# A change to a kernel

A Trainium2 kernel in Tile. Each change is traced through the code before it is run; then its result is given, and at the end why.

## The inputs

From the reference program:

~~~python
D_MODEL = 1024
BATCH = 1
SEQ = 256
DEPTH = 2
HEAD_DIM = 64
N_HEADS_A = 8
N_KV_A = 2
HPG_A = N_HEADS_A // N_KV_A
N_HEADS_B = 8
N_HEADS = N_HEADS_A + N_HEADS_B
WIDTH_A = N_HEADS_A * HEAD_DIM
WIDTH_B = N_HEADS_B * HEAD_DIM
MIX_WIDTH = WIDTH_A + WIDTH_B
KV_A = N_KV_A * HEAD_DIM
IN_SPLITS = (WIDTH_A, KV_A, KV_A, KV_A, KV_A, KV_A, KV_A, N_HEADS_A * 3, WIDTH_B, WIDTH_B, WIDTH_B)
IN_WIDTH = sum(IN_SPLITS)
CMP_LEN = 32
CMP_STRIDE = 16
CMP_HIDDEN = 256
SEL_BLOCK = 64
SEL_TOPK = 16
WIN_A = 512
NSA_QBLOCK = 64
DIL_PAIRS = ((128, 1), (512, 4), (2048, 16))
N_BUCKETS = 32
MAX_DISTANCE = 2048
D_FF = 2816
N_EXPERTS = 8
TOP_K = 2
D_FF_EXPERT = 3584
MOE_CHUNK = 256
RMS_EPS = 1e-6
NEG = -1e30
SCALE = HEAD_DIM ** -0.5
kernel_name = 'hymba_nsa_dilated_moe_trunk'
_drawn_inputs = setup_inputs
def setup_inputs(seed: int = 0) -> dict:
    key = jax.random.key(seed)
    k = jax.random.split(key, 24)
    n_dense = (DEPTH + 1) // 2
    n_moe = DEPTH // 2
    def nrm(kk, shape, scale):
        return jax.random.normal(kk, shape, jnp.float32) * scale
    def gain(kk, shape):
        return 1.0 + 0.02 * jax.random.normal(kk, shape, jnp.float32)
    return {
        'x': nrm(k[0], (BATCH, SEQ, D_MODEL), 1.0),
        'rel_bias': nrm(k[1], (N_BUCKETS, N_HEADS), 0.5),
        'attn_norm': gain(k[2], (DEPTH, D_MODEL)),
        'w_in': nrm(k[3], (DEPTH, D_MODEL, IN_WIDTH), D_MODEL ** -0.5),
        'nsa_q_norm': gain(k[4], (DEPTH, HEAD_DIM)),
        'nsa_k_norm': gain(k[5], (DEPTH, 3, HEAD_DIM)),
        'cmp_pos': nrm(k[6], (DEPTH, 2, CMP_LEN, HEAD_DIM), 0.1),
        'cmp_w1': nrm(k[7], (DEPTH, 2, CMP_LEN * HEAD_DIM, CMP_HIDDEN), (CMP_LEN * HEAD_DIM) ** -0.5),
        'cmp_b1': nrm(k[8], (DEPTH, 2, CMP_HIDDEN), 0.01),
        'cmp_w2': nrm(k[9], (DEPTH, 2, CMP_HIDDEN, HEAD_DIM), CMP_HIDDEN ** -0.5),
        'dil_q_norm': gain(k[10], (DEPTH, HEAD_DIM)),
        'dil_k_norm': gain(k[11], (DEPTH, HEAD_DIM)),
        'out_norm': gain(k[12], (DEPTH, MIX_WIDTH)),
        'w_out': nrm(k[13], (DEPTH, MIX_WIDTH, D_MODEL), MIX_WIDTH ** -0.5),
        'ffn_norm': gain(k[14], (DEPTH, D_MODEL)),
        'ffn_w_gate': nrm(k[15], (n_dense, D_MODEL, D_FF), D_MODEL ** -0.5),
        'ffn_w_up': nrm(k[16], (n_dense, D_MODEL, D_FF), D_MODEL ** -0.5),
        'ffn_w_down': nrm(k[17], (n_dense, D_FF, D_MODEL), D_FF ** -0.5),
        'router_w': nrm(k[18], (n_moe, D_MODEL, N_EXPERTS), D_MODEL ** -0.5),
        'exp_w_gate': nrm(k[19], (n_moe, N_EXPERTS, D_MODEL, D_FF_EXPERT), D_MODEL ** -0.5),
        'exp_w_up': nrm(k[20], (n_moe, N_EXPERTS, D_MODEL, D_FF_EXPERT), D_MODEL ** -0.5),
        'exp_w_down': nrm(k[21], (n_moe, N_EXPERTS, D_FF_EXPERT, D_MODEL), D_FF_EXPERT ** -0.5),
    }
def setup_inputs(seed=0):
    import zlib
    import numpy as np
    out = dict(_drawn_inputs(seed))
    spreads = {}
    factors = {'nsa_k_norm': 3.559, 'cmp_b1': 3.361, 'dil_q_norm': 2.712, 'dil_k_norm': 3.335}
    for name, (base, spread) in spreads.items():
        noise = np.random.default_rng([zlib.crc32(name.encode()), seed]).standard_normal(out[name].shape)
        drawn = base * np.exp(spread * noise) if base else spread * noise
        out[name] = jnp.asarray(drawn.astype(out[name].dtype))
    for name, factor in factors.items():
        out[name] = (out[name] * factor).astype(out[name].dtype)
    return out
~~~

## The kernel

This version passes the check below. Parts that the changes do not touch are left out, as marked.

~~~python
import math
from contextlib import ExitStack
import numpy as np
import concourse.bass as bass
import concourse.tile as tile
from concourse import mybir
from concourse._compat import with_exitstack
F32 = mybir.dt.float32
F32R = mybir.dt.float32r
BF16 = mybir.dt.bfloat16
I32 = mybir.dt.int32
U32 = mybir.dt.uint32
AF = mybir.ActivationFunctionType
ALU = mybir.AluOpType
AX = mybir.AxisListType
PSUM = bass.MemoryType.PSUM
DRAM = bass.MemoryType.DRAM
S = 256
NT = 2
D = 1024
KD = 8
L = 2
HD = 64
DFF = 2816
KFF = DFF // 128
NE = 8
FE = 3584
EPS = 1e-6
BIG = 1e30
NCMP = 15
W_A = 1304
GELU_C = math.sqrt(2.0 / math.pi)
C_ID, C_TRI, C_IOTA, C_BDM, C_VALID, C_END = 0, 128, 256, 386, 394, 396
R_AN, R_FN, R_ON, R_POS, R_B1, R_END = 0, 16, 32, 48, 112, 120
W1_AFTER = 0
MM, TR, ACC = 3, 2, 2
COMPRESS_FIRST = False
SQ = 2
PER = 1
N_RAW, N_PART, SPARE = 4, 5, 8
class Weights:
    def __init__(self, nc, specs, plain, raw_pool, part_pool, n_raw, n_part):
        self.nc, self.specs, self.plain = nc, specs, plain
        self.raw_pool, self.part_pool = raw_pool, part_pool
        self.n_raw, self.n_part = n_raw, n_part
        self.raw = {}
        self.spare = {}
        self.loaded = self.used = 0
    def load(self, upto):
        while self.loaded < min(upto, len(self.specs)):
            src, nk, w = self.specs[self.loaded]
            if self.loaded in self.spare:
                t = self.raw_pool.tile([128, 2048], F32, name="raw", tag=self.spare[self.loaded])
            else:
                t = self.raw_pool.tile([128, 2048], F32, name="raw", tag="raw", bufs=self.n_raw)
            self.nc.sync.dma_start(out=t[:, :nk * w].rearrange("p (k w) -> p k w", w=w), in_=src)
            self.raw[self.loaded] = t
            self.loaded += 1
    def take_raw(self, i):
        self.load(i + 1)
        _, nk, w = self.specs[i]
        return self.raw.pop(i)[:, :nk * w].rearrange("p (k w) -> p k w", w=w)
    def take(self):
        while self.used in self.plain:
            self.used += 1
        raw = self.take_raw(self.used)
        _, nk, w = self.specs[self.used]
        self.used += 1
        out = []
        step = max(1, 1024 // w // 2 * 2)
        for k in range(0, nk, step):
            m = min(step, nk - k)
            src = raw[:, k:k + m, :].rearrange("p k w -> p (k w)")
            hi = self.part_pool.tile([128, 1024], F32R, name="whi", tag="whi", bufs=self.n_part)
            lo = self.part_pool.tile([128, 1024], F32R, name="wlo", tag="wlo", bufs=self.n_part)
            self.nc.scalar.activation(hi[:, :m * w], src, AF.Copy)
            self.nc.vector.tensor_tensor(out=lo[:, :m * w], in0=src, in1=hi[:, :m * w].bitcast(F32), op=ALU.subtract)
            out += [(hi[:, i * w:(i + 1) * w], lo[:, i * w:(i + 1) * w]) for i in range(m)]
        return out
@with_exitstack
def trunk_kernel(ctx: ExitStack, tc: tile.TileContext, T: dict, out: bass.AP):
    nc = tc.nc
    pe, act, dve, pool, sp = nc.tensor, nc.scalar, nc.vector, nc.gpsimd, nc.sync
    const = ctx.enter_context(tc.tile_pool(name="const", bufs=1))
    main = ctx.enter_context(tc.tile_pool(name="main", bufs=1))
    ps = ctx.enter_context(tc.tile_pool(name="ps", bufs=2, space=PSUM))
    dram = ctx.enter_context(tc.tile_pool(name="dram", bufs=1, space=DRAM))
    def bank(tag, bufs, name):
        return ps.tile([128, 512], F32, name=name, tag=tag, bufs=bufs)
    def mm_bank(name):
        return bank("mm", MM, name)
    def tr_bank(name):
        return bank("tr", TR, name)
    def cmp_bank(name):
        return bank("cmp", 1, name)
    def acc_bank(name):
        return bank("acc", ACC, name)
    BANKS_A = (tr_bank,)
    BANKS_B = (tr_bank, cmp_bank)
    specs, plain, w1_at = [], set(), []
    def cols(w, k0, nk, c0, cw):
        specs.append((w[k0 * 128:(k0 + nk) * 128, c0:c0 + cw].rearrange("(k p) f -> p k f", p=128), nk, cw))
    def rows(w, r0, nk):
        specs.append((w[r0 * 128:(r0 + nk) * 128, :].rearrange("(k p) f -> p k f", p=128), nk, D))
    A_CHUNKS = [(512, 512), (1024, 280), (0, 512)]
    B_CHUNKS = [(512, 512), (0, 512), (1024, 512)]
    FFN_CHUNKS = [(c, min(512, DFF - c)) for c in range(0, DFF, 512)]
    MOE_CHUNKS = [(c, 512) for c in range(0, FE, 512)]
# ... lines 109 to 147 left out
    ws = Weights(nc, specs, plain, main, main, N_RAW, N_PART)
    ws.spare = {i: f"x{(i - first) % (N_RAW + SPARE) - N_RAW}" for i in range(first, len(specs))
                if (i - first) % (N_RAW + SPARE) >= N_RAW}
    h = [main.tile([128, D], F32, name=f"h{t}") for t in range(NT)]
    vec0 = const.tile([R_FN, 128], F32, name="vec0")
    sp.dma_start(out=vec0, in_=T["attn_norm"].rearrange("l (k p) -> (l k) p", p=128))
    cc = const.tile([128, C_END], F32, name="cc")
# ... lines 155 to 161 left out
    ident = cc[:, C_ID:C_ID + 128]
    tri = cc[:, C_TRI:C_TRI + 128]
    iota = cc[:, C_IOTA:C_IOTA + NE]
    slot = cc[:, C_IOTA + 1:C_IOTA + 129]
    bdm = cc[:, C_BDM:C_BDM + 8]
    valid = cc[:, C_VALID:C_VALID + 1]
    def columns(vec, name):
        n = vec.shape[0]
        b = tr_bank(name)
        pe.transpose(b[:, :n], vec, ident[:n, :n])
        v = const.tile([128, n], F32, name=name)
        act.activation(v, b[:, :n], AF.Copy)
        return v
    vectors = {R_AN: columns(vec0, "gv0")}
    def column(row, n=1):
        first = R_FN if row >= R_FN else R_AN
        return vectors[first][:, row - first:row - first + n]
    def gain(row, l, k):
        return column(row + l * KD + k)
    def late_constants():
        vec1 = const.tile([R_END - R_FN, 128], F32, name="vec1")
# ... lines 183 to 188 left out
        vec2 = const.tile([12, 2, HD], F32, name="vec2")
# ... lines 190 to 194 left out
        relb = const.tile([32, 16], F32, name="relb")
        pool.dma_start(out=relb, in_=T["rel_bias"])
        w2 = const.tile([128, L * 2, 2, HD], F32, name="w2")
        pool.dma_start(out=w2, in_=T["cmp_w2"].rearrange("l v (u p) d -> p (l v) u d", p=128))
        wr = const.tile([128, KD, NE], F32, name="wr")
# ... lines 200 to 202 left out
        hg = const.tile([128, 12], F32, name="hg")
        act.activation(hg, tv2[:, :12], AF.Copy)
        qg = const.tile([128, 12], F32, name="qg")
        dve.tensor_scalar(out=qg, in0=hg, scalar1=-(HD ** -0.5), scalar2=None, op0=ALU.mult)
        return hg, qg, relb, w2, wr
    ones = const.tile([128, 128], BF16, name="ones")
    dve.memset(ones, 1.0)
    before = const.tile([128, 128], BF16, name="before")
    dve.tensor_copy(before, tri)
    scr = dram.tile([16, 512], F32, name="scr")
    def bias_rows(apool):
        oh = apool.tile([32, 512], F32, name="oh", tag="ns", bufs=2)
        pool.dma_start(out=oh, in_=T["c_onehot"])
        cn = apool.tile([16, 512], F32, name="cn", tag="ns", bufs=2)
        pool.dma_start(out=cn, in_=T["c_neg"])
        b = tr_bank("bias")
        pe.matmul(b[0:16, :], relb, oh, start=True, stop=True)
        rv = apool.tile([16, 512], F32, name="rv", tag="pt", bufs=2)
        dve.scalar_tensor_tensor(out=rv, in0=b[0:16, :], scalar=-1.0, in1=cn, op0=ALU.mult, op1=ALU.add)
        sp.dma_start(out=scr, in_=rv)
    def rsqrt(ms, shape, name):
        y = main.tile(shape, F32, name=f"y_{name}", tag="rs_y_" + name, bufs=2)
        w = main.tile(shape, F32, name=f"w_{name}", tag="rs_w_" + name)
        ish = main.tile(shape, I32, name=f"i_{name}", tag="rs_i_" + name)
        dve.tensor_single_scalar(out=ish, in_=ms.bitcast(I32), scalar=1, op=ALU.logical_shift_right)
        dve.tensor_scalar(out=y.bitcast(I32), in0=ish, scalar1=-1.0, scalar2=float(0x5f3759df),
                          op0=ALU.mult, op1=ALU.add)
        for _ in range(3):
            dve.tensor_tensor(out=w, in0=y, in1=y, op=ALU.mult)
            dve.scalar_tensor_tensor(out=w, in0=w, scalar=-0.5, in1=ms, op0=ALU.mult, op1=ALU.mult)
            dve.scalar_tensor_tensor(out=y, in0=w, scalar=1.5, in1=y, op0=ALU.add, op1=ALU.mult)
        return y
    def mean_eps(ss, shape, n, name):
        ms = main.tile(shape, F32, name=f"ms_{name}", tag="rs_m_" + name, bufs=2)
        dve.tensor_scalar(out=ms, in0=ss, scalar1=1.0 / n, scalar2=EPS, op0=ALU.mult, op1=ALU.add)
        return ms
    def row_rstd(src, n, name):
        ss = main.tile([128, NT], F32, name="ss", tag="ss_" + name, bufs=2)
        for t in range(NT):
            junk = main.tile([128, D], BF16, name="junk", tag="junk")
            act.activation(junk[:, :n], src[t], AF.Square, accum_out=ss[:, t:t + 1])
        return rsqrt(mean_eps(ss, [128, NT], n, name), [128, NT], name)
    def split_psum(hi, lo, src, scale=None):
        if scale is None:
            act.activation(hi, src, AF.Copy)
            dve.tensor_tensor(out=lo, in0=src, in1=hi.bitcast(F32), op=ALU.subtract)
        else:
            act.activation(hi, src, AF.Copy, scale=scale)
            dve.scalar_tensor_tensor(out=lo, in0=src, scalar=scale, in1=hi.bitcast(F32),
                                     op0=ALU.mult, op1=ALU.subtract)
    def transpose_split(src, row, l, hi, lo, ks):
        for i in range(0, len(ks), 2):
            b = tr_bank("ut").rearrange("p (k t) -> p k t", k=2)
            for j in range(2):
                c = (i + j) * 128
                for t in range(NT):
                    pe.transpose(b[:, j, t * 128:(t + 1) * 128], src[t][:, c:c + 128], ident)
            for j in range(2):
                split_psum(hi[:, i + j, :], lo[:, i + j, :], b[:, j, :], gain(row, l, ks[i + j]))
    def lift(row, l, c0, cw, hi, lo):
        ks = range(c0 // 128, (c0 + cw) // 128)
        k = slice(ks[0], ks[-1] + 1)
        transpose_split([h[t][:, c0:c0 + cw] for t in range(NT)], row, l, hi[:, k, :], lo[:, k, :], ks)
    def turn_h(c0, cw, ht):
        for k in range(c0 // 128, (c0 + cw) // 128, 2):
            b = tr_bank("ut")
            for j in range(2):
                for t in range(NT):
                    pe.transpose(b[:, j * S + t * 128:j * S + (t + 1) * 128], h[t][:, (k + j) * 128:(k + j + 1) * 128],
                                 ident)
            dst = ht[:, k:k + 2, :].rearrange("p k t -> p (k t)")
            if k % 4:
                dve.tensor_copy(dst, b)
            else:
                act.activation(dst, b, AF.Copy)
    def residual(c0, cw, y, scale=None):
        for t in range(NT):
            f = h[t][:, c0:c0 + cw]
            if scale is None:
                dve.tensor_tensor(out=f, in0=y[t], in1=f, op=ALU.add)
            else:
                dve.scalar_tensor_tensor(out=f, in0=y[t], scalar=scale[:, t:t + 1], in1=f, op0=ALU.mult, op1=ALU.add)
    def parts():
        hi = main.tile([128, KD, S], F32R, name="uhi", tag="uhi")
        lo = main.tile([128, KD, S], F32R, name="ulo", tag="ulo")
        return hi, lo
    def column_groups(c, fine):
        return [(0, 256), (256, 256)] if fine and c == 1 else [(0, 512)]
    def out_banks(bank, cw):
        if cw == 512:
            return [bank("y") for _ in range(NT)]
        b = bank("y")
        return [b[:, t * cw:(t + 1) * cw] for t in range(NT)]
    def product3(dst, xh, xl, wh, wl, first, last):
        pe.matmul(dst, xh, wh, start=first, stop=False)
        pe.matmul(dst, xl, wh, start=False, stop=False)
        pe.matmul(dst, xh, wl, start=False, stop=last)
    def dense(dst, hi, lo, cw):
        for half in range(2):
            for k, (wh, wl) in enumerate(ws.take(), half * 4):
                for t in range(NT):
                    c = slice(t * 128, (t + 1) * 128)
                    product3(dst[t][:, :cw], hi[:, k, c], lo[:, k, c], wh, wl, k == 0, k == KD - 1)
    def attention(l, apool, hi, lo, following):
        ta = [main.tile([128, 4, 384], F32, name=f"ta{g}", tag=f"x{g}") for g in range(2)]
        tb = main.tile([128, 8, 256], F32, name="tb", tag="x3")
        xp = [apool.tile([128, 16, 2, 16], F32, name=f"xp{i}", tag=f"xp{i}") for i in range(2)]
        cp = [apool.tile([128, 8, 16], F32, name=f"cp{i}") for i in range(NT)]
# ... lines 311 to 318 left out
        def back_to_front(tbl, hd, x0, n, step=1):
            last = tbl.shape[-1] - 1 - x0
            return tbl[:, hd, last:(last - n * step if last >= n * step else None):-step]
        rs = row_rstd(h, D, "h")
        qv = main.tile([128, 2, NT, 512], F32, name="qv", tag="x7")
        qa, vb = qv[:, 0], qv[:, 1]
        pa = main.tile([128, NT, W_A - 512], F32, name="pa", tag="x6")
        pb = main.tile([128, NT, 1024], F32, name="pb", tag="x5")
        def project(c0, cw, off=0):
            dst = [mm_bank("pj") for _ in range(NT)]
            dense(dst, hi, lo, cw)
            return dst
        def evacuate(dst, pj, c0, cw):
            for t in range(NT):
                act.activation(pj[:, t, c0:c0 + cw], dst[t][:, :cw], AF.Copy, scale=rs[:, t:t + 1])
        def head_rstd(src, n, name, scale=None):
            ss = apool.tile([128, NT, n], F32, name="hss", tag="hss_" + name)
            for t in range(NT):
                sq = apool.tile([128, 512], F32, name="sq", tag="sq", bufs=SQ)
# ... lines 338 to 346 left out
            return r
        def norm_heads(dst, pj, c0, name, paired=False):
            r = head_rstd([[dst[t]] for t in range(NT)], 8, name, rs)
            for t in range(NT):
# ... lines 351 to 360 left out
        def norm_keys():
            k = [[pa[:, t, 256:384], pa[:, t, 512:640]] for t in range(NT)]
            r = head_rstd(k, 4, "ka")
            for t in range(NT):
                for i in range(2):
                    v = k[t][i].rearrange("p (n d) -> p n d", d=HD)
                    dve.tensor_tensor(out=v, in0=v, in1=r[:, t, 2 * i:2 * i + 2].unsqueeze(2)
                                      .to_broadcast([128, 2, HD]), op=ALU.mult)
        def heads_t(dst, pj, c0, n, scale):
            for i in range(0, n, 2):
                m = min(2, n - i)
# ... lines 372 to 381 left out
        def branch(units, t, scores, vpj, tbl, banks):
            J = 128 * (t + 1)
            x0 = 128 * (1 - t)
            nj = t + 1
            def front(u, k):
                b = banks[k % len(banks)]("sc")
                ns = apool.tile([128, 512], F32, name="ns", tag="ns", bufs=2)
                mn = apool.tile([128, 4], F32, name="mn", tag="mn", bufs=3)
                scores(b, u)
                for i, (hd, _, _, den) in enumerate(u):
                    c = slice(i * J, (i + 1) * J)
                    dve.tensor_tensor_reduce(ns[:, c], b[:, c], back_to_front(tbl[hd // 4], hd % 4, x0, J), 1.0, 3.0e38,
                                             ALU.add, ALU.min, mn[:, i:i + 1])
                    act.activation(ns[:, c], ns[:, c], AF.Exp, bias=mn[:, i:i + 1], scale=-1.0,
                                   accum_out=den[:, hd:hd + 1])
                return u, ns
            def back(ns, k):
                b = tr_bank("pT")
                for i in range(4):
                    pe.transpose(b[:, i * 128:(i + 1) * 128], ns[:, i * 128:(i + 1) * 128], ident)
                pt = apool.tile([128, 512], F32, name="pt", tag="pt", bufs=2)
                if k % 2:
                    act.activation(pt, b, AF.Copy)
                else:
                    dve.tensor_copy(pt, b)
                return pt
            def last(u, pt):
                for i, (hd, vc, o, _) in enumerate(u):
                    for j in range(nj):
                        c = (i * nj + j) * 128
                        pe.matmul(o[:, hd * HD:(hd + 1) * HD], pt[:, c:c + 128], vpj[:, j, vc:vc + HD], start=(j == 0), stop=(j == nj - 1))
# ... lines 413 to 415 left out
        oa = apool.tile([128, NT, 512], F32, name="oa", tag="o")
        g3 = apool.tile([128, NT, 8, 3], F32, name="g3")
        def combine(o, den, t, br):
            r = apool.tile([128, 8], F32, name="rd", tag="rd", bufs=2)
            dve.reciprocal(out=r, in_=den)
            cf = apool.tile([128, 8], F32, name="cf", tag="cf", bufs=2)
# ... lines 422 to 427 left out
            if br != 1:
                dst = main.tile([128, 512], F32, name="part", tag="junk")
# ... lines 430 to 433 left out
        def compress_load():
            kv = apool.tile([128, 4, 2, HD], F32, name="kv", tag="kv")
            for t in range(NT):
                for r in range(2):
                    act.dma_start(out=kv[t * 64:(t + 1) * 64, :, r, :],
                                  in_=pa[r::2, t, 0:256].rearrange("p (i d) -> p i d", d=HD))
            return kv
        def compress(kv):
# ... lines 442 to 463 left out
            hs = apool.tile([128, 128], F32, name="hs")
# ... lines 465 to 467 left out
            gelu = apool.tile([128, 4, 4, 32], F32, name="gelu", tag="xp0")
# ... lines 469 to 477 left out
            gr = apool.tile([128, 2, 2, 4, 16], F32, name="gr")
# ... lines 479 to 487 left out
            kc = apool.tile([32, 2, HD], F32, name="kc")
            act.activation(kc[:, 0, :], b3[0:32, 0:HD], AF.Copy, scale=0.5)
            bd = apool.tile([128, 8, HD], F32, name="bd", tag="kv")
            dve.tensor_tensor(out=bd, in0=b3[:, 64:64 + HD].unsqueeze(1).to_broadcast([128, 8, HD]),
                              in1=bdm.unsqueeze(2).to_broadcast([128, 8, HD]), op=ALU.mult)
            sq = apool.tile([32, HD], F32, name="ksq")
            ss = apool.tile([32, 1], F32, name="kss")
# ... lines 495 to 500 left out
            kct = apool.tile([128, 2, 16], F32, name="kct")
# ... lines 502 to 506 left out
        def compressed(t, qh, ql, kct, bd):
# ... lines 508 to 512 left out
            cs = apool.tile([128, 8, NCMP], F32, name="cs", tag="cs")
# ... lines 514 to 518 left out
            mn = apool.tile([128, 8], F32, name="cmn", tag="cmn")
# ... lines 520 to 522 left out
            den = apool.tile([128, 8], F32, name="cden", tag="cden")
# ... lines 524 to 526 left out
            ct = apool.tile([128, 128], F32, name="ct", tag="ct")
# ... lines 528 to 531 left out
        def group_a(dq):
            q = main.tile([128, 2, 4, S], F32R, name="qta", tag="x2")
            k = apool.tile([128, 2, 2, S], F32R, name="kta")
# ... lines 535 to 542 left out
            e3 = apool.tile([128, NT, 24], F32, name="e3")
# ... lines 544 to 546 left out
            for t in range(NT):
                J = 128 * (t + 1)
                o = [acc_bank(f"o{br}") for br in range(2)]
                den = [apool.tile([128, 8], F32, name=f"den{br}", tag="den", bufs=4) for br in range(2)]
                def scores(b, u):
                    for i in range(0, len(u), 2):
                        g, qi = divmod(u[i][0], 4)
                        p = slice(g * 64, g * 64 + 64)
                        c = slice(t * 128, (t + 1) * 128)
                        product3(b[:, i * J:(i + 2) * J].rearrange("p (b j) -> p b j", b=2), qh[p, qi, c], ql[p, qi, c],
                                 kh[p, :, 0:J], kl[p, :, 0:J], True, True)
# ... lines 558 to 567 left out
        def group_b(ob):
            qkt = main.tile([128, 8, S], F32, name="qktb", tag="x4")
# ... lines 570 to 572 left out
            for t in range(NT):
                J = 128 * (t + 1)
                n = 4 // (t + 1)
                o = acc_bank("o")
                den = apool.tile([128, 8], F32, name="den", tag="den", bufs=4)
                def scores(b, u):
                    for i, (hd, _, _, _) in enumerate(u):
                        qi, r = divmod(hd, 2)
                        p = slice(r * 64, r * 64 + 64)
                        pe.matmul(b[:, i * J:(i + 1) * J], qt[p, qi, t * 128:(t + 1) * 128], kt[p, qi, 0:J],
                                  start=True, stop=True)
# ... lines 584 to 586 left out
                rd = apool.tile([128, 8], F32, name="rd", tag="rd", bufs=2)
                dve.reciprocal(out=rd, in_=den)
                dve.tensor_tensor(out=ob[:, t, :].rearrange("p (i d) -> p i d", d=HD),
                                  in0=o.rearrange("p (i d) -> p i d", d=HD),
                                  in1=rd.unsqueeze(2).to_broadcast([128, 8, HD]), op=ALU.mult)
        def w_out(oh, ol, scale, banks, after=None):
            for c in range(2):
                w = ws.take()
# ... lines 595 to 611 left out
        po = main.tile([128, 8, S], F32R, name="po", tag="uhi")
        transpose_split([oa[:, t, :] for t in range(NT)], R_ON, l, po[:, 0:4], po[:, 4:8], range(4))
        ra = row_rstd([oa[:, t, :] for t in range(NT)], 512, "oa")
        ob = apool.tile([128, NT, 512], F32, name="ob", tag="o")
        group_b(ob)
        pob = main.tile([128, 8, S], F32R, name="pob", tag="x4")
# ... lines 618 to 620 left out
        nxt, after = following()
        w_out(pob[:, 0:4], pob[:, 4:8], rb, (mm_bank, acc_bank), after)
        return nxt
    def ffn(l, hi, lo):
        rs = row_rstd(h, D, "h")
        th, tl = [[main.tile([128, 8, S], F32R, name=name, tag=f"x{x0 + i}") for i in range(3)]
                  for name, x0 in (("th", 1), ("tl", 4))]
        def turn(c0, cw, hc):
            for f in range(0, cw // 128, 2):
                b = tr_bank("fT")
                for j in range(2):
                    for t in range(NT):
                        pe.transpose(b[:, j * S + t * 128:j * S + (t + 1) * 128],
                                     hc[:, t, (f + j) * 128:(f + j + 1) * 128], ident)
                i, k = divmod(c0 // 128 + f, 8)
                split_psum(th[i][:, k:k + 2, :].rearrange("p k t -> p (k t)"),
                           tl[i][:, k:k + 2, :].rearrange("p k t -> p (k t)"), b)
        for i, (c0, cw) in enumerate(FFN_CHUNKS):
            gh = main.tile([128, 2, NT, 512], F32, name="gh", tag=("x0", "x7")[i % 2])
# ... lines 640 to 650 left out
        hi, lo = parts()
# ... lines 652 to 662 left out
    def moe(l, mpool, ht):
        wg = mpool.tile([128, KD, NE], F32, name="wg")
# ... lines 665 to 669 left out
        mx = mpool.tile([128, NT, 8], F32, name="mx")
        ix = mpool.tile([128, NT, 8], U32, name="ix")
# ... lines 672 to 674 left out
        fx = mpool.tile([128, NT, 8], F32, name="fx")
        dve.tensor_copy(fx, ix)
        ie = iota.unsqueeze(1).to_broadcast([128, NT, NE])
        def per_expert(v):
            return v.unsqueeze(2).to_broadcast([128, NT, NE])
        one = [mpool.tile([128, NT, NE], F32, name=f"one{i}") for i in range(2)]
        sel = mpool.tile([128, NT, NE], BF16, name="sel")
# ... lines 682 to 686 left out
        pe.matmul(rb[:, NE:2 * NE], ones, sel[:, 0, :], start=True, stop=False)
        pe.matmul(rb[:, NE:2 * NE], before, sel[:, 1, :], start=False, stop=True)
        pos = mpool.tile([128, NT, NE], F32, name="pos")
        dve.scalar_tensor_tensor(out=pos, in0=rb[:, 0:2 * NE].rearrange("p (t e) -> p t e", t=NT), scalar=1.0, in1=sel,
                                 op0=ALU.add, op1=ALU.mult)
        rs = row_rstd(h, D, "h")
        def gather(e):
            so = mpool.tile([128, NT, 128], F32, name="so", tag="so", bufs=2)
            for t in range(NT):
                dve.tensor_scalar(out=so[:, t, :], in0=slot, scalar1=pos[:, t, e:e + 1], scalar2=None,
                                  op0=ALU.is_equal)
            x = main.tile([128, 2, KD, 128], F32R, name="xe", tag=("ulo", "uhi")[e % 2])
            for k in range(0, KD, 4):
                b = tr_bank("ga")
                for j in range(4):
                    for t in range(NT):
                        pe.matmul(b[:, j * 128:(j + 1) * 128], h[t][:, (k + j) * 128:(k + j + 1) * 128], so[:, t, :],
                                  start=(t == 0), stop=(t == NT - 1))
                for j in range(4):
                    split_psum(x[:, 0, k + j, :], x[:, 1, k + j, :], b[:, j * 128:(j + 1) * 128], gain(R_FN, l, k + j))
            b = tr_bank("rl")
            for t in range(NT):
                pe.matmul(b[:, 0:1], so[:, t, :], rs[:, t:t + 1], start=(t == 0), stop=(t == NT - 1))
            rl = mpool.tile([128, 1], F32, name="rl", tag="rl", bufs=2)
            dve.tensor_copy(rl, b[:, 0:1])
            held[e] = so, x, rl
        held = {}
        gather(0)
        gt = mpool.tile([128, 2, NT], F32, name="gt")
# ... lines 716 to 721 left out
        gte = mpool.tile([128, NT, NE], F32, name="gte")
# ... lines 723 to 725 left out
        def place(e):
            so = held[e][0]
            b = tr_bank("pl")
            for t in range(NT):
                pe.transpose(b[:, t * 128:(t + 1) * 128], so[:, t, :], ident)
            for t in range(NT):
                pe.matmul(b[:, 256:257], so[:, t, :], gte[:, t, e:e + 1], start=(t == 0), stop=(t == NT - 1))
            st = mpool.tile([128, S], F32R, name="st", tag="st", bufs=2)
            act.activation(st, b[:, 0:256], AF.Copy)
            gs = mpool.tile([128, 1], F32, name="gs", tag="gs", bufs=2)
            dve.tensor_copy(gs, b[:, 256:257])
            return st, gs
        cb = tr_bank("count")
        for t in range(NT):
            pe.matmul(cb[:, 0:NE], ones, sel[:, t, :], start=(t == 0), stop=(t == NT - 1))
        most = mpool.tile([128, 1], F32, name="most")
        dve.tensor_reduce(out=most, in_=cb[:, 0:NE], axis=AX.X, op=ALU.max)
        flag = mpool.tile([128, 1], I32, name="flag")
        dve.tensor_scalar(out=flag, in0=most, scalar1=-128.0, scalar2=0.0, op0=ALU.add, op1=ALU.max)
        over = nc.values_load(flag[0:1, 0:1], min_val=0, max_val=128)
        acc = [mpool.tile([128, D], F32, name=f"acc{t}") for t in range(NT)]
        def weigh(c, gs, y, yhl):
            f = slice(c * 512, (c + 1) * 512)
            split_psum(yhl[:, 0, f], yhl[:, 1, f], y, gs)
        def scatter(e, c, t, st, yhl):
            f = slice(c * 512, (c + 1) * 512)
            b = tr_bank("scat")
            pe.matmul(b, st[:, t * 128:(t + 1) * 128], yhl[:, 0, f], start=True, stop=False)
            pe.matmul(b, st[:, t * 128:(t + 1) * 128], yhl[:, 1, f], start=False, stop=True)
            dve.tensor_tensor(out=acc[t][:, f], in0=(acc if e else h)[t][:, f], in1=b, op=ALU.add)
        seq = [(e, c) for e in range(NE) for c in range(len(MOE_CHUNKS))]
        state = {}
        def gate_up(e, c, between):
            _, x, rl = held[e]
            for w in range(2):
                b = mm_bank("eg" if w == 0 else "eu")
                for half in range(2):
                    for k, (wh, wl) in enumerate(ws.take(), half * 4):
                        product3(b, x[:, 0, k, :], x[:, 1, k, :], wh, wl, k == 0, k == KD - 1)
                    if (w, half) == (0, 1):
                        between()
                if w == 0:
                    sg = mpool.tile([128, 512], F32, name="esg", tag="esg")
                    act.activation(sg, b, AF.Silu, scale=rl)
            hc = mpool.tile([128, 512], F32, name="ehc", tag="ehc", bufs=2)
            dve.scalar_tensor_tensor(out=hc, in0=b, scalar=rl, in1=sg, op0=ALU.mult, op1=ALU.mult)
            return hc
        def turn(hc):
            b = tr_bank("eT")
            for f in range(4):
                pe.transpose(b[:, f * 128:(f + 1) * 128], hc[:, f * 128:(f + 1) * 128], ident)
            th = mpool.tile([128, 4, 128], F32R, name="eth", tag="eth")
            tl = mpool.tile([128, 4, 128], F32R, name="etl", tag="etl")
            split_psum(th.rearrange("p f t -> p (f t)"), tl.rearrange("p f t -> p (f t)"), b)
            return th, tl
        def down(e, c, th, tl):
            if c == 0:
                state["y"] = [acc_bank("ey") for _ in range(2)]
            y = state["y"]
            final = c == len(MOE_CHUNKS) - 1
            w = []
            for half in range(2):
                w += ws.take()
                ks = range(4) if half else ()
                if not final:
                    ks = range(half * 2, half * 2 + 2)
                for k, n in [(k, n) for n in range(2) for k in ks] if final else [(k, n) for k in ks for n in range(2)]:
                    f = slice(n * 512, (n + 1) * 512)
                    product3(y[n], th[:, k, :], tl[:, k, :], w[k][0][:, f], w[k][1][:, f],
                             c == 0 and k == 0, final and k == 3)
            if c == 1:
                state["place"] = place(e)
            if final:
                st, gs = state["place"]
                yhl = mpool.tile([128, 2, D], F32R, name="yhl", tag="yhl")
                for n in range(2):
                    weigh(n, gs, y[n], yhl)
                    left.extend((e, n, t, st, yhl) for t in range(NT))
        prev = None
        left = []
        parts_of = []
        def between():
            if prev is not None:
                parts_of[:] = turn(prev[2])
        for i, (e, c) in enumerate(seq):
            if c == 3 and e + 1 < NE:
                gather(e + 1)
            hc = gate_up(e, c, between)
            if prev is not None:
                down(*prev[:2], *parts_of)
            for _ in range(PER if c else 0):
                if left:
                    scatter(*left.pop(0))
            prev = (e, c, hc)
        between()
        down(*prev[:2], *parts_of)
        for e, n, t, st, yhl in left:
            scatter(e, n, t, st, yhl)
        def store():
            for n in range(2):
                for t in range(NT):
                    f = slice(n * 512, (n + 1) * 512)
                    sp.dma_start(out=out[0, t * 128:(t + 1) * 128, f], in_=acc[t][:, f])
# ... lines 829 to 832 left out
    def beyond(l, mpool, acc, pos, gte, rs):
        pg = mpool.tile([128, 2, NT, NE], F32, name="pg")
        dve.tensor_scalar(out=pg[:, 0], in0=pos, scalar1=-128.0, scalar2=None, op0=ALU.add)
        dve.tensor_copy(pg[:, 1], gte)
        keep = dram.tile([128, 2 * NT, NE], F32, name="keep")
        sp.dma_start(out=keep, in_=pg.rearrange("p a t e -> p (a t) e"))
        def piece(src, nk, w):
            t = main.tile([128, 2048], F32, name="raw", tag="raw", bufs=4).rearrange("p (k w) -> p k w", w=w)
            sp.dma_start(out=t, in_=src.rearrange("e (k p) f -> p (e k) f", p=128))
            return t
        with tc.For_i(0, NE, 1) as e:
            es = bass.ds(e, 1)
            c = mpool.tile([128, 2 * NT, 1], F32, name="bc", tag="bc")
            sp.dma_start(out=c, in_=keep[:, :, es])
            so = mpool.tile([128, NT, 128], F32, name="bso", tag="so", bufs=2)
# ... lines 848 to 854 left out
            gs = mpool.tile([128, 2], F32, name="bgs", tag="rl", bufs=2)
            dve.tensor_copy(gs, b[:, 0:2])
            x = main.tile([128, KD, 128], F32, name="bx", tag="uhi")
# ... lines 858 to 864 left out
            for n in range(len(MOE_CHUNKS)):
                f = slice(n * 512, (n + 1) * 512)
                gu = []
                for w in ("exp_w_gate", "exp_w_up"):
                    b = mm_bank("bgu")
                    for half in range(2):
                        wt = piece(T[w][l // 2, es, half * 512:(half + 1) * 512, f], 4, 512)
                        for kk in range(4):
                            k = half * 4 + kk
                            pe.matmul(b, x[:, k, :], wt[:, kk, :], start=(k == 0), stop=(k == KD - 1))
                    gu.append(b)
                sg = mpool.tile([128, 512], F32, name="bsg", tag="esg")
                act.activation(sg, gu[0], AF.Silu, scale=gs[:, 1:2])
                hc = mpool.tile([128, 512], F32, name="bhc", tag="ehc", bufs=2)
                dve.scalar_tensor_tensor(out=hc, in0=gu[1], scalar=gs[:, 1:2], in1=sg, op0=ALU.mult, op1=ALU.mult)
                b = tr_bank("bT")
                for j in range(4):
                    pe.transpose(b[:, j * 128:(j + 1) * 128], hc[:, j * 128:(j + 1) * 128], ident)
                ht = mpool.tile([128, 512], F32, name="bht", tag="eth")
# ... lines 884 to 895 left out
            st = mpool.tile([128, S], F32, name="bst", tag="st", bufs=2)
            act.activation(st, b[:, 0:256], AF.Copy)
            for m in range(2):
                f = slice(m * 512, (m + 1) * 512)
                ys = mpool.tile([128, 512], F32, name="bys", tag="yhl")
# ... lines 901 to 905 left out
    hi, lo = parts()
# ... lines 907 to 909 left out
    for l in range(L):
        def to_ffn():
            hi, lo = parts()
            return (hi, lo), lambda c0, cw: lift(R_FN, l, c0, cw, hi, lo)
        def to_moe():
            ht = main.tile([128, KD, S], F32, name="ht", tag="uhi")
            return ht, lambda c0, cw: turn_h(c0, cw, ht)
        with tc.tile_pool(name=f"attn{l}", bufs=1) as apool:
# ... lines 918 to 922 left out
        else:
            with tc.tile_pool(name=f"moe{l}", bufs=1) as mpool:
# ... lines 925 to 944 left out
_INS = ['x', 'rel_bias', 'attn_norm', 'w_in', 'nsa_q_norm', 'nsa_k_norm', 'cmp_pos', 'cmp_w1', 'cmp_b1', 'cmp_w2',
        'dil_q_norm', 'dil_k_norm', 'out_norm', 'w_out', 'ffn_norm', 'ffn_w_gate', 'ffn_w_up', 'ffn_w_down',
        'router_w', 'exp_w_gate', 'exp_w_up', 'exp_w_down']
_OUTS = [((1, S, D), 'float32')]
def kernel(**inputs):
# ... lines 950 to 958 left out
    for name, a in values.items():
        a = _np.ascontiguousarray(a)
        arrays[f"in_{name}_dram"] = a
        args[name] = nc.dram_tensor(f"in_{name}_dram", a.shape, _mybir.dt.from_np(a.dtype), kind="ExternalInput").ap()
    outs = []
    for i, (shape, dtype) in enumerate(_OUTS):
        dt = _mybir.dt.from_np(_np.dtype(dtype))
        outs.append(nc.dram_tensor(f"out_{i}_dram", shape, dt, kind="ExternalOutput").ap())
# ... lines 967 to 972 left out
~~~

## The check

Each version is built for the chip and then run in the instruction-level simulator with its race detector on. The run must end, and the outputs must be finite and agree with the reference within bounds. A version can fail by a data race, a semaphore race, a deadlock, NaN or inf, wrong values, a read of memory that it has not written, or a refusal by the build. The simulator fills memory that was never written with NaN and refuses most reads of bytes that still belong to an earlier tile. Tile gives a tile its slot at its first write; tiles of one tag take their slots in the order in which the code first writes them, while other ready work may be reordered; a deadlock over slots is found when the kernel is built. The race detector takes semaphore waits and drains, with what follows from them, as order. Queue order serves between TensorE's matmuls and transposes, except in the row-tile case below; on another engine it does not order a compute instruction's write after an earlier compute instruction's read, whatever the distance. It also counts as data races, when nothing orders them, two engines on one PSUM bank and 32-partition quadrant, reads included; two matmuls from different row tiles of one tiling mode into one bank and quadrant; and two Pool instructions in which different Q7 cores both read or both write the same 16 partitions, the cores being counted from each operand's start partition. A wait on an engine's compute instruction covers its earlier compute instructions. Most reads of SBUF or PSUM bytes last written under another tensor's name are refused, padding included.

## Change 1, to the kernel above

~~~diff
--- before.py
+++ after.py
@@ -45,6 +45,7 @@
         self.n_raw, self.n_part = n_raw, n_part
         self.raw = {}
         self.spare = {}
+        self.ready, self.open = [], None
         self.loaded = self.used = 0
     def load(self, upto):
         while self.loaded < min(upto, len(self.specs)):
@@ -60,13 +61,12 @@
         self.load(i + 1)
         _, nk, w = self.specs[i]
         return self.raw.pop(i)[:, :nk * w].rearrange("p (k w) -> p k w", w=w)
-    def take(self):
+    def halves(self):
         while self.used in self.plain:
             self.used += 1
         raw = self.take_raw(self.used)
         _, nk, w = self.specs[self.used]
         self.used += 1
-        out = []
         step = max(1, 1024 // w // 2 * 2)
         for k in range(0, nk, step):
             m = min(step, nk - k)
@@ -75,8 +75,24 @@
             lo = self.part_pool.tile([128, 1024], F32R, name="wlo", tag="wlo", bufs=self.n_part)
             self.nc.scalar.activation(hi[:, :m * w], src, AF.Copy)
             self.nc.vector.tensor_tensor(out=lo[:, :m * w], in0=src, in1=hi[:, :m * w].bitcast(F32), op=ALU.subtract)
-            out += [(hi[:, i * w:(i + 1) * w], lo[:, i * w:(i + 1) * w]) for i in range(m)]
-        return out
+            yield [(hi[:, i * w:(i + 1) * w], lo[:, i * w:(i + 1) * w]) for i in range(m)]
+    def take(self):
+        return [x for half in self.halves() for x in half]
+    def ahead(self, n, loads):
+        while n:
+            if self.open is None:
+                if self.used >= len(self.specs):
+                    return
+                self.open = self.halves()
+            half = next(self.open, None)
+            if half is None:
+                self.open = None
+                self.load(self.used + loads)
+            else:
+                self.ready.append(half)
+                n -= 1
+    def take_half(self):
+        return self.ready.pop(0)
 @with_exitstack
 def trunk_kernel(ctx: ExitStack, tc: tile.TileContext, T: dict, out: bass.AP):
     nc = tc.nc
@@ -689,11 +705,28 @@
         pos = mpool.tile([128, NT, NE], F32, name="pos")
         dve.scalar_tensor_tensor(out=pos, in0=rb[:, 0:2 * NE].rearrange("p (t e) -> p t e", t=NT), scalar=1.0, in1=sel,
                                  op0=ALU.add, op1=ALU.mult)
+        cb = tr_bank("count")
+        for t in range(NT):
+            pe.matmul(cb[:, 0:NE], ones, sel[:, t, :], start=(t == 0), stop=(t == NT - 1))
+        few = mpool.tile([128, NE], F32, name="few")
+        dve.tensor_scalar(out=few, in0=cb[:, 0:NE], scalar1=64.0, scalar2=None, op0=ALU.is_le)
+        number = mpool.tile([128, NE], I32, name="number")
+        dve.tensor_copy(number, cb[:, 0:NE])
+        most = mpool.tile([128, 1], F32, name="most")
+        dve.tensor_reduce(out=most, in_=cb[:, 0:NE], axis=AX.X, op=ALU.max)
+        again = mpool.tile([128, 128], F32, name="again")
+        dve.memset(again[:, 0:64], 0.0)
+        dve.memset(again[:, 64:128], -64.0)
+        both = mpool.tile([128, 128], F32, name="both")
+        for i in range(2):
+            dve.tensor_tensor(out=both[:, i * 64:(i + 1) * 64], in0=ident[:, 0:64], in1=ident[:, 64:128], op=ALU.add)
         rs = row_rstd(h, D, "h")
         def gather(e):
+            own = mpool.tile([128, 128], F32, name="own", tag="own")
+            dve.scalar_tensor_tensor(out=own, in0=again, scalar=few[:, e:e + 1], in1=slot, op0=ALU.mult, op1=ALU.add)
             so = mpool.tile([128, NT, 128], F32, name="so", tag="so", bufs=2)
             for t in range(NT):
-                dve.tensor_scalar(out=so[:, t, :], in0=slot, scalar1=pos[:, t, e:e + 1], scalar2=None,
+                dve.tensor_scalar(out=so[:, t, :], in0=own, scalar1=pos[:, t, e:e + 1], scalar2=None,
                                   op0=ALU.is_equal)
             x = main.tile([128, 2, KD, 128], F32R, name="xe", tag=("ulo", "uhi")[e % 2])
             for k in range(0, KD, 4):
@@ -709,7 +742,7 @@
                 pe.matmul(b[:, 0:1], so[:, t, :], rs[:, t:t + 1], start=(t == 0), stop=(t == NT - 1))
             rl = mpool.tile([128, 1], F32, name="rl", tag="rl", bufs=2)
             dve.tensor_copy(rl, b[:, 0:1])
-            held[e] = so, x, rl
+            held[e] = so, x, rl, pe.value_load(number[0:1, e:e + 1], min_val=0, max_val=S)
         held = {}
         gather(0)
         gt = mpool.tile([128, 2, NT], F32, name="gt")
@@ -735,11 +768,6 @@
             gs = mpool.tile([128, 1], F32, name="gs", tag="gs", bufs=2)
             dve.tensor_copy(gs, b[:, 256:257])
             return st, gs
-        cb = tr_bank("count")
-        for t in range(NT):
-            pe.matmul(cb[:, 0:NE], ones, sel[:, t, :], start=(t == 0), stop=(t == NT - 1))
-        most = mpool.tile([128, 1], F32, name="most")
-        dve.tensor_reduce(out=most, in_=cb[:, 0:NE], axis=AX.X, op=ALU.max)
         flag = mpool.tile([128, 1], I32, name="flag")
         dve.tensor_scalar(out=flag, in0=most, scalar1=-128.0, scalar2=0.0, op0=ALU.add, op1=ALU.max)
         over = nc.values_load(flag[0:1, 0:1], min_val=0, max_val=128)
@@ -755,44 +783,72 @@
             dve.tensor_tensor(out=acc[t][:, f], in0=(acc if e else h)[t][:, f], in1=b, op=ALU.add)
         seq = [(e, c) for e in range(NE) for c in range(len(MOE_CHUNKS))]
         state = {}
-        def gate_up(e, c, between):
-            _, x, rl = held[e]
-            for w in range(2):
-                b = mm_bank("eg" if w == 0 else "eu")
-                for half in range(2):
-                    for k, (wh, wl) in enumerate(ws.take(), half * 4):
-                        product3(b, x[:, 0, k, :], x[:, 1, k, :], wh, wl, k == 0, k == KD - 1)
-                    if (w, half) == (0, 1):
-                        between()
-                if w == 0:
-                    sg = mpool.tile([128, 512], F32, name="esg", tag="esg")
-                    act.activation(sg, b, AF.Silu, scale=rl)
-            hc = mpool.tile([128, 512], F32, name="ehc", tag="ehc", bufs=2)
+        def by_number(e, many, few):
+            with tc.If(held[e][3] > 64) as cond:
+                many()
+            with cond.Else():
+                few()
+        def mixed(src, name, n):
+            dst = mpool.tile([128, n, 128], F32R, name=name)
+            pool.tensor_copy(dst.rearrange("p k (i t) -> p i k t", i=2), src[:, :, :, 0:64])
+            return dst
+        def gate(e):
+            _, x, rl, _ = held[e]
+            b = mm_bank("eg")
+            for half in range(4):
+                for k, (wh, wl) in enumerate(ws.take_half(), half * 2):
+                    product3(b, x[:, 0, k, :], x[:, 1, k, :], wh, wl, k == 0, k == KD - 1)
+                ws.ahead(1, deep)
+            sg = mpool.tile([128, 512], F32, name="esg", tag="esg")
+            act.activation(sg, b, AF.Silu, scale=rl)
+            return sg
+        def up(e, sg):
+            _, x, rl, _ = held[e]
+            b = mm_bank("eu")
+            xm = state["xm"]
+            w = [x for _ in range(4) for x in ws.take_half()]
+            def many():
+                for k, (wh, wl) in enumerate(w):
+                    product3(b, x[:, 0, k, :], x[:, 1, k, :], wh, wl, k == 0, k == KD - 1)
+            def few():
+                for k, (wh, wl) in enumerate(w):
+                    pe.matmul(b, xm[:, k, :], wh, start=(k == 0), stop=False)
+                    pe.matmul(b, xm[:, k, :], wl, start=False, stop=(k == KD - 1))
+            by_number(e, many, few)
+            hc = mpool.tile([128, 512], F32, name="ehc", tag="ehc")
             dve.scalar_tensor_tensor(out=hc, in0=b, scalar=rl, in1=sg, op0=ALU.mult, op1=ALU.mult)
             return hc
-        def turn(hc):
+        def turn(e, hc):
             b = tr_bank("eT")
-            for f in range(4):
-                pe.transpose(b[:, f * 128:(f + 1) * 128], hc[:, f * 128:(f + 1) * 128], ident)
-            th = mpool.tile([128, 4, 128], F32R, name="eth", tag="eth")
-            tl = mpool.tile([128, 4, 128], F32R, name="etl", tag="etl")
-            split_psum(th.rearrange("p f t -> p (f t)"), tl.rearrange("p f t -> p (f t)"), b)
-            return th, tl
-        def down(e, c, th, tl):
+            def many():
+                for f in range(4):
+                    pe.transpose(b[:, f * 128:(f + 1) * 128], hc[:, f * 128:(f + 1) * 128], ident)
+            def few():
+                for f in range(4):
+                    pe.matmul(b[:, f * 128:(f + 1) * 128], hc[:, f * 128:(f + 1) * 128], both, start=True, stop=True)
+            by_number(e, many, few)
+            ht = mpool.tile([128, 2, 4, 128], F32R, name="eth", tag="eth")
+            split_psum(ht[:, 0].rearrange("p f t -> p (f t)"), ht[:, 1].rearrange("p f t -> p (f t)"), b)
+            return ht, mixed(ht, "htm", 4)
+        def down(e, c, ht):
             if c == 0:
                 state["y"] = [acc_bank("ey") for _ in range(2)]
             y = state["y"]
             final = c == len(MOE_CHUNKS) - 1
-            w = []
-            for half in range(2):
-                w += ws.take()
-                ks = range(4) if half else ()
-                if not final:
-                    ks = range(half * 2, half * 2 + 2)
-                for k, n in [(k, n) for n in range(2) for k in ks] if final else [(k, n) for k in ks for n in range(2)]:
+            w = [x for _ in range(4) for x in ws.take_half()]
+            ht, htm = ht
+            steps = [(k, n) for n in range(2) for k in range(4)] if final else [(k, n) for k in range(4) for n in range(2)]
+            def many():
+                for k, n in steps:
                     f = slice(n * 512, (n + 1) * 512)
-                    product3(y[n], th[:, k, :], tl[:, k, :], w[k][0][:, f], w[k][1][:, f],
+                    product3(y[n], ht[:, 0, k, :], ht[:, 1, k, :], w[k][0][:, f], w[k][1][:, f],
                              c == 0 and k == 0, final and k == 3)
+            def few():
+                for k, n in steps:
+                    f = slice(n * 512, (n + 1) * 512)
+                    pe.matmul(y[n], htm[:, k, :], w[k][0][:, f], start=(c == 0 and k == 0), stop=False)
+                    pe.matmul(y[n], htm[:, k, :], w[k][1][:, f], start=False, stop=(final and k == 3))
+            by_number(e, many, few)
             if c == 1:
                 state["place"] = place(e)
             if final:
@@ -803,22 +859,27 @@
                     left.extend((e, n, t, st, yhl) for t in range(NT))
         prev = None
         left = []
-        parts_of = []
-        def between():
-            if prev is not None:
-                parts_of[:] = turn(prev[2])
+        deep = N_RAW + SPARE
+        ws.ahead(N_PART, deep)
         for i, (e, c) in enumerate(seq):
             if c == 3 and e + 1 < NE:
                 gather(e + 1)
-            hc = gate_up(e, c, between)
+            if c == 0:
+                state["xm"] = mixed(held[e][1], "xm", KD)
+            sg = gate(e)
+            ht = None
             if prev is not None:
-                down(*prev[:2], *parts_of)
+                ht = turn(prev[0], prev[2])
+            hc = up(e, sg)
+            ws.ahead(4, deep)
+            if prev is not None:
+                down(*prev[:2], ht)
+                ws.ahead(4, deep)
             for _ in range(PER if c else 0):
                 if left:
                     scatter(*left.pop(0))
             prev = (e, c, hc)
-        between()
-        down(*prev[:2], *parts_of)
+        down(*prev[:2], turn(prev[0], prev[2]))
         for e, n, t, st, yhl in left:
             scatter(e, n, t, st, yhl)
         def store():
@@ -875,7 +936,7 @@
                     gu.append(b)
                 sg = mpool.tile([128, 512], F32, name="bsg", tag="esg")
                 act.activation(sg, gu[0], AF.Silu, scale=gs[:, 1:2])
-                hc = mpool.tile([128, 512], F32, name="bhc", tag="ehc", bufs=2)
+                hc = mpool.tile([128, 512], F32, name="bhc", tag="ehc")
                 dve.scalar_tensor_tensor(out=hc, in0=gu[1], scalar=gs[:, 1:2], in1=sg, op0=ALU.mult, op1=ALU.mult)
                 b = tr_bank("bT")
                 for j in range(4):
~~~

### Trace

1. Hunks in order.
- `Weights.__init__`: adds `ready`, `open`.
- `take` becomes the generator `halves`; `take`, `ahead`, `take_half` are added. Tags whi, wlo (`bufs=N_PART`=5), raw, spare tags x0..x7.
- `cb` count block moves up (tag tr); new mpool tiles `few`, `number`, `again`, `both`.
- `gather`: new `own`; `so` compares against `own`; a TensorE register is loaded from `number`.
- Old count block removed; `flag` still reads `most`.
- `gate_up` splits into `gate` and `up`; `by_number` adds `tc.If`/`Else`; `mixed` copies on GpSimd into `xm`, `htm`; `turn` and `down` get many/few arms; ehc goes to one buffer; eth doubles, etl goes.
- Main loop: `ws.ahead` calls, order gate, turn, up, down.
- `beyond`: `bhc` drops `bufs=2`.

2. Half accounting. Gate and up specs have nk=4, w=512: step 2, two halves per spec, four per matrix. Down specs (`rows`, w=1024, nk=2 to fit 2048 columns): step `max(1, 0)`=1, four halves per chunk. `ahead(5)` makes ready hold 5. `gate` pops one and adds one four times: 5. `up` pops 4: 1, `ahead(4)`: 5. `down` likewise. On the last trip `up` leaves one half, the first of down(prev); the `ahead(4)` after it adds the other three and the first of down(last), and the `ahead(4)` after down(prev) adds the rest of down(last) until `self.used >= len(self.specs)` returns. No pop meets an empty list, given the spec count.

3. Slots of whi/wlo. Can a half wait on a reader that is behind it? In `gate`, trip 0: pop H0, trace its matmuls, then create H5 in H0's slot. In `up`: pop four, the If block reads them, and the four new halves are created after the block. At most five are live; the splits are written outside every If, before it. No cycle. PSUM count is unchanged: mm 3, tr 2, acc 2, cmp 1 is 8 banks.

4. Order of weights. The spec list (lines 109 to 147) is left out and untouched. The old consumption per trip was gate (2 specs), up (2), down(prev) (2), with no down on trip 0. The new order of pops is gate, up, down(prev), with the same exception. The sequence matches. `halves` skips `plain` before `take_raw`, while `ahead` tests `used` before that skip; whether a plain index ends the list is not printed.

5. Raw prefetch. `self.load(self.used + loads)` with 12 loads cycles over raw (4) and x0..x7 (8): spec i+12 reuses the slot of spec i. It is called once a generator is exhausted, so spec `used-1` has all its splits traced; live raws are `used..used+11`, twelve slots. The DMA waits on splits already traced, which wait on matmuls already traced. This closes.

6. `cb` moved. The count bank is now taken while `rb` may still be live: two tr slots, and `pos` reads `rb` before. `few`, `number`, `most` all read `cb` on VectorE, one PSUM input each. `ones` as lhsT puts the count on all 128 partitions, so `few[:, e:e+1]` is whole. `number` is written before `pe.value_load`.

7. New SBUF tiles. `again` is covered by two memsets, columns 0:64 and 64:128. `both[p, i*64+j] = ident[p,j] + ident[p,64+j]`; both inputs start at partition 0. `own` is written whole before `so`. `mixed` reads `src[:, :, :, 0:64]` of shape [128,2,n,64] and writes `dst` viewed as p i k t, the same shape, covering all n×128 columns. Sources are SBUF, so GpSimd's lack of a PSUM port is not met. The F32R bits are already rounded hi and lo parts; on GpSimd writing float32r the Trainium skill does not say.

8. GpSimd neighbours. Consecutive Pool instructions are the `xm` and `htm` copies. Every operand starts at partition 0 with 128 partitions, so core k reads and writes partitions 16k..16k+15 each time; the rule on different Q7 cores cannot fire. Reuse of the single `htm` slot follows its release by the down matmuls, through Tile's semaphores.

9. Values, many arm. `few`=0, so `own`=`slot`, and the arms are the old instructions. The conditions `> 64` and `is_le 64` are complementary on the same count.

10. Values, few arm. Taking `slot` column j as j+1 (its constant is left out; `pos` is rank+1), `own` is j+1 for j<64 and j−63 above: token at pos p fills slots p−1 and p+63. Unselected tokens have pos 0 and match nothing. `gate` runs unconditionally on duplicated `x`, so `sg` rows j and j+64 are equal, as are `rl` and `gs`.
`xm` columns 0:64 are hi, 64:128 lo. Up rows: hi·(wh+wl) in 0:64, lo·(wh+wl) in 64:128. `hc` is linear in `b` with equal `sg`, `rl`, so rows j and j+64 are partial sums.
`turn`: `hc[:, f].T @ both` gives column c = hc[c mod 64] + hc[64 + c mod 64], the full value. `htm` takes hi and lo of columns 0:64; `y` rows j and j+64 are again partial sums, scaled by equal `gs`. `st` is `so` transposed with both slots set, so `scatter` adds them. The result is right.

11. Accumulation across If blocks. `y[0]`, `y[1]` are separate banks; start is set at c==0, k==0 for each n in whichever arm runs, and an expert's count is fixed across chunks. Note `down` receives prev's e, and `held[e][3]` follows it. In `turn.few`, four start=True matmuls share one bank; the Trainium skill, PSUM — Partial Sum Buffer, states that such a matmul clears bits, not data, and nothing accumulates here. Its warning on two open groups per bank does not apply.

12. Tiles first written inside If. `eu`, `eT` and `ey` (c==0) are created outside and first written in either arm. Their slot must be free on entry. `eu`: mm has eg plus two others. `eT`: earlier tr users (gather, place, scatter) have readers traced before. `ey`: previous `weigh` is traced a trip earlier. Either arm writes all 512 columns on 128 partitions under the same name. How the builder places the first write across arms is not printed.

13. ehc with one buffer. Trip i: `turn(prev)` reads hc(i−1), and is traced before `up` writes hc(i). The write waits only on an earlier block. `beyond` now agrees on the tag's buffer count. `xm` for e+1 is written at c==0, after up(e,6), its last reader.

14. Space. Added per partition: `xm` 4096, `htm` 2048, `again`, `both`, `own` 512 each, `few`, `number` 32 each; ehc frees 2048; eth plus etl stays 4096. Growth is about 5.7 KiB in mpool; the total cannot be formed, the attention pool and others being partly left out.

15. Registers. Eight values are loaded on TensorE only, and the arms hold TensorE instructions only. At most two are live at once, e and e+1.

16. Weighing. No printed line gives a race, a cycle, an unwritten read or a wrong value. The remaining risks are all at build: the If on a TensorE-only register, PSUM tiles first written inside an arm, the float32r GpSimd copy, and SBUF space. The riskiest new access is the single-buffered `hc`, closed by `ht = turn(prev[0], prev[2])` standing before `hc = up(e, sg)`. The forecast is a pass, with a refusal by the build as the next most likely outcome.

Verdict before the run: it passes the check (chance of passing: 57 in 100).

### Result

The version passed the check. It also gave the right result on a Trainium2 chip.

## Why change 1 passed

A near version read memory that it had not written, or went out of bounds:

~~~text
RuntimeError: Attempt to read data for psum tensor eT_5070 (id: 240) accessed memory that's potentially conflicting with
  - ga_4785 (line 105, id: 234)
~~~

From that version to this one:

~~~diff
--- before.py
+++ after.py
@@ -718,6 +718,7 @@
         dve.memset(again[:, 0:64], 0.0)
         dve.memset(again[:, 64:128], -64.0)
-        both = mpool.tile([128, 64], F32, name="both")
-        dve.tensor_tensor(out=both, in0=ident[:, 0:64], in1=ident[:, 64:128], op=ALU.add)
+        both = mpool.tile([128, 128], F32, name="both")
+        for i in range(2):
+            dve.tensor_tensor(out=both[:, i * 64:(i + 1) * 64], in0=ident[:, 0:64], in1=ident[:, 64:128], op=ALU.add)
         rs = row_rstd(h, D, "h")
         def gather(e):
@@ -825,5 +826,5 @@
             def few():
                 for f in range(4):
-                    pe.matmul(b[:, f * 128:f * 128 + 64], hc[:, f * 128:(f + 1) * 128], both, start=True, stop=True)
+                    pe.matmul(b[:, f * 128:(f + 1) * 128], hc[:, f * 128:(f + 1) * 128], both, start=True, stop=True)
             by_number(e, many, few)
             ht = mpool.tile([128, 2, 4, 128], F32R, name="eth", tag="eth")
~~~

The weak point is the `eT` bank in `turn`. After `by_number`, `split_psum(ht[:, 0]..., ht[:, 1]..., b)` reads all 512 columns of `b`, whichever arm ran. The many arm's four transposes write 4×128 columns. The few arm must do the same, although `mixed` keeps only `src[:, :, :, 0:64]`.

Two changes secure that. `both` is `[128, 128]` with the same 64 columns stored twice, and the matmul writes `b[:, f * 128:(f + 1) * 128]`.

The near version had `both` as `[128, 64]` and wrote `b[:, f * 128:f * 128 + 64]`. That covers 4×64 = 256 columns and leaves 64:128 of every block unwritten under `eT`. The message matches: a read of `eT_5070` conflicts with `ga_4785`, the `tr_bank("ga")` tile of `gather`, an earlier holder of a tr slot. The reader is likely the `act.activation` in `split_psum`; the message does not name it. It also shows that the few arm ran.

The deciding rule is the check's: most reads of bytes last written under another tensor's name are refused. On a chip (near version not run) the stale columns would reach only `ht[..., 64:128]`, which the few arm of `down` never reads, since it uses `htm`.

The trace in hindsight. Step 12 decided it: "Either arm writes all 512 columns on 128 partitions under the same name", with step 7 on `both` and step 10 on `turn`. Step 16 ranked the single-buffered `hc` riskiest; the near version broke on `eT` coverage instead. One figure is off: step 14's items sum to a growth of 5696 bytes per partition, about 5.6 KiB and not 5.7 KiB, which decides nothing. Steps 2 and 4 rested on the left-out spec list, step 10 on the left-out `slot` constant, step 12 on builder behaviour. The pass settles the open build doubts: the If on a TensorE-only register, PSUM tiles first written inside an arm, the float32r GpSimd copy and SBUF space. The chip run gave the right result on these inputs.

To carry over. When If/Else arms write a PSUM tile from a rotating tag and a reader after the block takes the whole bank, check that each arm writes every column that reader touches, even columns whose values are later dropped.
